# A change to a kernel

A Trainium2 kernel in Tile for eight cores. Each change is traced through the code before it is run; then its result is given, and at the end why.

## The inputs

From the reference program:

~~~python
D_MODEL = 2048
BATCH = 1
SEQ = 512
DEPTH = 1
N_MIXERS = 4
N_HEADS = 16
HEAD_DIM = D_MODEL // N_HEADS
MLA_HEADS = 16
MLA_Q_LORA = 512
MLA_KV_LORA = 512
MLA_NOPE = 128
MLA_ROPE = 64
MLA_V = 128
ROPE_THETA = 10000.0
HGRN_EXPAND = 128
HGRN_HEADS = D_MODEL // HGRN_EXPAND
HGRN_KDIM = HGRN_EXPAND
HGRN_VDIM = D_MODEL // HGRN_HEADS
HGRN_CHUNK = 64
Q_BLOCK = 128
MOBA_BLOCK = 256
MOBA_TOPK = 3
MOBA_Q_CHUNK = 16
D_FF = 4 * D_MODEL
ALPHA = float((2 * DEPTH) ** 0.25)
BETA = float((8 * DEPTH) ** -0.25)
LN_EPS = 1e-5
RMS_EPS = 1e-6
N_MLA_LAYERS = len(range(0, DEPTH, N_MIXERS))
N_HGRN_LAYERS = len(range(1, DEPTH, N_MIXERS))
N_SB_LAYERS = len(range(2, DEPTH, N_MIXERS))
N_MOBA_LAYERS = len(range(3, DEPTH, N_MIXERS))
kernel_name = "hybrid_mla_hgrn2_stickbreak_moba_deepnorm"
F32 = jnp.float32
_drawn_inputs = setup_float32
def setup_float32(seed: int = 0) -> dict:
    key = jax.random.key(0)
    ks = jax.random.split(key, 20)
    def dense(k, shape, fan_in, scale=1.0):
        return jax.random.normal(k, shape, F32) * (scale * fan_in ** -0.5)
    def gain(k, shape):
        return 1.0 + 0.05 * jax.random.normal(k, shape, F32)
    D = D_MODEL
    mla_in_w = MLA_Q_LORA + MLA_KV_LORA + MLA_ROPE
    return {
        "x": jax.random.normal(ks[0], (BATCH, SEQ, D), F32),
        "mla_w_in": dense(ks[1], (N_MLA_LAYERS, D, mla_in_w), D),
        "mla_q_norm": gain(ks[2], (N_MLA_LAYERS, MLA_Q_LORA)),
        "mla_kv_norm": gain(ks[3], (N_MLA_LAYERS, MLA_KV_LORA)),
        "mla_w_uq": dense(ks[4], (N_MLA_LAYERS, MLA_Q_LORA, MLA_HEADS * (MLA_NOPE + MLA_ROPE)), MLA_Q_LORA),
        "mla_w_ukv": dense(ks[5], (N_MLA_LAYERS, MLA_KV_LORA, MLA_HEADS * (MLA_NOPE + MLA_V)), MLA_KV_LORA),
        "mla_w_o": dense(ks[6], (N_MLA_LAYERS, MLA_HEADS * MLA_V, D), MLA_HEADS * MLA_V, BETA),
        "hgrn_w_in": dense(ks[7], (N_HGRN_LAYERS, D, 4 * D), D),
        "hgrn_lb_logits": 0.1 * jax.random.normal(ks[8], (DEPTH, D), F32),
        "hgrn_o_norm": gain(ks[9], (N_HGRN_LAYERS, D)),
        "hgrn_w_o": dense(ks[10], (N_HGRN_LAYERS, D, D), D, BETA),
        "sb_w_in": dense(ks[11], (N_SB_LAYERS, D, 3 * D), D),
        "sb_w_o": dense(ks[12], (N_SB_LAYERS, D, D), D, BETA),
        "moba_w_in": dense(ks[13], (N_MOBA_LAYERS, D, 3 * D), D),
        "moba_w_o": dense(ks[14], (N_MOBA_LAYERS, D, D), D, BETA),
        "ln_g": gain(ks[15], (DEPTH, 2, D)),
        "ln_b": 0.02 * jax.random.normal(ks[16], (DEPTH, 2, D), F32),
        "mlp_w1": dense(ks[17], (DEPTH, D, D_FF), D),
        "mlp_w2": dense(ks[18], (DEPTH, D_FF, D), D_FF, BETA),
    }
def setup_float32(seed=0):
    import zlib
    import numpy as np
    out = dict(_drawn_inputs(seed))
    spreads = {}
    factors = {'mla_q_norm': 8.0, 'mla_kv_norm': 8.0}
    for name, (base, spread) in spreads.items():
        noise = np.random.default_rng([zlib.crc32(name.encode()), seed]).standard_normal(out[name].shape)
        drawn = base * np.exp(spread * noise) if base else spread * noise
        out[name] = __import__('jax').numpy.asarray(drawn.astype(out[name].dtype))
    for name, factor in factors.items():
        out[name] = (out[name] * factor).astype(out[name].dtype)
    return out
def setup_inputs():
    return {k: jnp.asarray(v).astype(jnp.bfloat16) for k, v in setup_float32(0).items()}
~~~

## The kernel

This version passes the check below.

~~~python
from functools import partial
import ml_dtypes
import numpy as np
import concourse.bass as bass
from concourse import mybir
BF = mybir.dt.bfloat16
F32 = mybir.dt.float32
F16 = mybir.dt.float16
ACT = mybir.ActivationFunctionType
ALU = mybir.AluOpType
AX = mybir.AxisListType
ET = mybir.EngineType
G8 = [list(range(8))]
ALPHA = float(2 ** 0.25)
LN_EPS = 1e-5
RMS_EPS = 1e-6
SCALE = float(192 ** -0.5)
CORES = ("core_a", "core_b", "hbm")
def input_shard_spec():
    return {
        "x": (None, "core_a", None),
        "mla_w_uq": (None, None, CORES),
        "mla_w_ukv": (None, None, CORES),
        "mla_w_o": (None, None, CORES),
        "mlp_w1": (None, None, CORES),
        "mlp_w2": (None, CORES, None),
    }
def rope_tables():
    inv = 1.0 / (10000.0 ** (np.arange(0, 64, 2, dtype=np.float32) / np.float32(64)))
    ang = np.arange(512, dtype=np.float32)[:, None] * inv[None, :].astype(np.float32)
    c, s = np.cos(ang).T, np.sin(ang).T
    return c, s
def kernel(tc, ins, outs):
    nc = tc.nc
    out = outs[0]
    x = ins["x"]
    nc.scalar.preload_act_table_set("natural_log_exp_and_others")
    with (
        tc.sbuf_pool(name="w", bufs=1) as wp,
        tc.sbuf_pool(name="t", bufs=2) as tp,
        tc.psum_pool(name="ps", bufs=8) as pp,
    ):
        def bank(dt=F32, n=512):
            return pp.tile([128, n], dt, name="bank", tag="bank")
        def sb(shape, dt, name, tag=None):
            return wp.tile(shape, dt, name=name, **({"tag": tag} if tag else {}))
        pid = nc.sync.partition_id()
        pid_dve = nc.vector.partition_id()
        quarter = pid % 4
        pr = np.arange(128)
        bf = ml_dtypes.bfloat16
        blk_np = ((pr[:, None] // 8 == pr[None, :] // 8) / 2048.0).astype(np.float32)
        sel8_np = (pr[None, :] % 8 == np.arange(8)[:, None]).astype(bf)
        rc, rs = rope_tables()
        tab_np = np.stack([rc, rs], 1).astype(np.float16)
        sign = np.where(pr // 32 % 2 == 0, 1.0, -1.0)
        rep_np = np.stack([np.eye(32)[:, pr % 32], np.eye(32)[:, pr % 32] * sign], 1).astype(np.float16)
        ktab_np = np.stack([a.reshape(2, 16, 2, 2, 128).transpose(4, 2, 0, 3, 1) for a in (rc, rs)], 1).reshape(128, 2, 2, 64).astype(np.float16)
        ones = sb([128, 128], BF, "ones")
        junk = sb([128, 512], BF, "junk")
        nc.vector.memset(junk[:], 0.0)
        nc.vector.memset(ones[:], 1.0)
        ident = sb([128, 128], BF, "ident")
        nc.gpsimd.affine_select(out=ident[:], in_=ones[:], compare_op=ALU.is_equal, fill=0.0, base=0, pattern=[[-1, 128]], channel_multiplier=1)
        permq = sb([128, 128], BF, "permq")
        iv, pv = (a[:].rearrange("p (a s j) -> p a s j", a=2, s=2) for a in (ident, permq))
        mask = sb([128, 128], BF, "mask")
        nc.gpsimd.affine_select(out=mask[:], in_=junk[:, 0:128], compare_op=ALU.is_ge, fill=-1e30, base=0, pattern=[[-1, 128]], channel_multiplier=1)
        xs = [sb([128, 2048], BF, f"x{t}", f"yb{t}") for t in range(2)]
        win = sb([128, 16, 256], BF, "win", "hid")
        wrope = sb([128, 16, 16], BF, "wrope")
        w_in = ins["mla_w_in"][0].rearrange("(k p) c -> p k c", p=128)
        tabd = nc.inline_tensor(tab_np)
        for t in range(2):
            nc.sync.dma_start(out=xs[t][:], in_=x[0, t * 128:(t + 1) * 128, :])
        for i in range(4):
            nc.sync.dma_start(out=win[:, 4 * i:4 * i + 4, :], in_=w_in[:, 4 * i:4 * i + 4, bass.ds(quarter * 256, 256)])
        vec = sb([40, 128], BF, "vec")
        vecO = sb([2, 128], BF, "vecO")
        rows = lambda a: a.rearrange("(k p) -> k p", p=128)
        nc.scalar.dma_start(out=vec[0:4, :], in_=rows(ins["mla_q_norm"][0]))
        nc.scalar.dma_start(out=vec[4:8, :], in_=rows(ins["mla_kv_norm"][0]))
        nc.scalar.dma_start(out=vec[8:24, :], in_=rows(ins["ln_g"][0, 0]))
        nc.scalar.dma_start(out=vec[24:40, :], in_=rows(ins["ln_b"][0, 0]))
        wuq = sb([128, 4, 384], BF, "wuq", "wuq")
        nc.sync.dma_start(out=wuq[:], in_=ins["mla_w_uq"][0].rearrange("(k p) c -> p k c", p=128))
        nc.sync.dma_start(out=wrope[:], in_=w_in[:, :, bass.ds(quarter * 16 + 1024, 16)])
        tab32 = sb([32, 2, 512], F16, "tab32", "obuf")
        nc.sync.dma_start(out=tab32[:], in_=tabd[:])
        ktab = sb([128, 2, 2, 64], F16, "ktab", "rowsT")
        ktabd = nc.inline_tensor(ktab_np)
        nc.sync.dma_start(out=ktab[:], in_=ktabd[:])
        wkv = sb([128, 4, 512], BF, "wkv", "wkv")
        nc.sync.dma_start(out=vecO[:], in_=rows(ins["ln_g"][0, 0])[bass.ds(pid * 2, 2), :])
        def const(shape, dt, name, arr, tag=None):
            t = sb(shape, dt, name, tag)
            d = nc.inline_tensor(arr, name=name + "_d")
            nc.gpsimd.dma_start(out=t[:], in_=d[:])
            return t
        sel8 = const([8, 128], BF, "sel8", sel8_np)
        gbs = sb([8, 4, 256], BF, "gbs")
        for i, n in enumerate(("ln_g", "ln_b")):
            nc.gpsimd.dma_start(out=gbs[:, i::2, :], in_=ins[n][0].rearrange("i (b f) -> b i f", b=8))
        rep = const([32, 2, 128], F16, "rep", rep_np)
        epsr = sb([128, 1], F32, "epsr")
        nc.vector.memset(epsr[:], RMS_EPS)
        epsl = sb([128, 1], F32, "epsl")
        nc.vector.memset(epsl[:], LN_EPS)
        big = sb([128, 4 * 2048], BF, "big")
        ag1 = [big[:, i * 2048:(i + 1) * 2048].bitcast(F16).rearrange("p (r f) -> p r f", r=8) for i in range(2)]
        krw = big[:, 4096:4352].bitcast(F16).rearrange("p (r f) -> p r f", r=8)
        xcT = sb([128, 2, 512], BF, "xcT")
        oT = [[sb([128, 8, 256], BF, f"oT{H}{h}") for h in range(2)] for H in range(2)]
        zTx = [sb([128, 8, 258], BF, f"zT0{c}") for c in range(2)]
        zT = [[a[:, :, 0:256] for a in zTx], [a[:] for a in oT[0]]]
        ob = [zT[t // 2][t % 2] for t in range(4)]
        rq = sb([128, 8, 2], F32, "rq")
        rx = [sb([128, 8, 4], F32, f"rx{H}") for H in range(2)]
        nN = oT[1][0][:, 0:4, :]
        shared = [big[:], xcT[:], rq[:]] + [b[:] for q in oT for b in q] + [a for a in zT[0]] + [b[:] for b in rx]
        wo = sb([128, 16, 256], BF, "wo")
        w1 = sb([128, 16, 1024], BF, "w1")
        w2 = sb([128, 8, 2048], BF, "w2")
        wor = ins["mla_w_o"][0].rearrange("(k p) c -> p k c", p=128)
        w1r = ins["mlp_w1"][0].rearrange("(k p) c -> p k c", p=128)
        w2r = ins["mlp_w2"][0].rearrange("(k p) c -> p k c", p=128)
        with (
            tc.collective(replica_groups=G8, shared_outs=shared, sems=32) as cc,
            tc.manual_schedule(engines={ET.PE, ET.Activation, ET.DVE, ET.Pool, ET.SP}),
        ):
            S = iter(cc.sems)
            def send(dst, src, how, **kw):
                s = next(S)
                inc = cc.remote_dma_broadcast_einops(dst, src, remote_sem=s, **how, **kw)
                return lambda: cc.wait_inc(s, inc, acquire=[dst])
            AG = {"repeat": "R p f -> S p R f"}
            arrive = {}
            def gate(dst, src):
                nc.vector.tensor_copy(dst, src)
            for i in range(2):
                nc.gpsimd.tensor_copy(pv[:, :, i], iv[:, :, 1 - i])
            krz = sb([128, 2, 512], F16, "krz")
            nc.gpsimd.memset(krz[:], 0.0)
            def warm(n):
                b = bank()
                for i in range(n):
                    nc.tensor.matmul(b[:], ones[:, 0:128], junk[:], start=True, stop=True)
            warm(7)
            gbx = sb([128, 4, 256], BF, "gbx")
            def gains2():
                for i in range(2):
                    b = bank()
                    nc.tensor.matmul(b[:], sel8[:], gbs[:, 2 * i:2 * i + 2, :].rearrange("p i f -> p (i f)"), start=True, stop=True)
                    nc.scalar.activation(gbx[:, 2 * i:2 * i + 2, :].rearrange("p i f -> p (i f)"), b[:], ACT.Copy, scale=ALPHA if i == 0 else 1.0)
            xT = sb([128, 16, 256], BF, "xT", "xT2")
            for t in range(2):
                for g in range(2):
                    b = bank(BF, 1024)
                    for i in range(8):
                        nc.tensor.transpose(b[:, i * 128:(i + 1) * 128], xs[t][:, (g * 8 + i) * 128:(g * 8 + i + 1) * 128], ident[:])
                    (nc.vector.tensor_copy if g == 0 else nc.scalar.copy)(
                        xT[:, g * 8:(g + 1) * 8, t * 128:(t + 1) * 128], b[:].rearrange("p (k c) -> p k c", k=8))
            bt = bank(BF, 1024)
            nc.tensor.transpose(bt[:, 0:40], vec[:], ident[0:40, 0:40])
            gv = sb([128, 42], F32, "gv")
            nc.vector.tensor_copy(gv[:, 0:40], bt[:, 0:40])
            for c in range(2):
                nc.vector.tensor_copy(zTx[c][:, :, 256:258].rearrange("p k i -> p i k"), gv[:, 8:40].rearrange("p (i k c) -> p c i k", i=2, c=2)[:, c])
            gains2()
            xo = sb([128, 16, 64], BF, "xo", "xo")
            nc.vector.tensor_copy(xo[:], xT[:, :, bass.ds((pid_dve % 4) * 64, 64)])
            p1 = sb([128, 2, 256], F16, "p1", "p1")
            gown = sb([128, 2], F32, "gown")
            nc.vector.tensor_copy(gown[:], gv[:, bass.ds((pid_dve % 4) * 2, 2)])
            sq = sb([128, 2, 256], BF, "sq", "sq")
            hps = [bank(), bank()]
            def mm1(c, ks):
                for k in ks:
                    nc.tensor.matmul(hps[c][:, 0:256], win[:, k, c * 128:(c + 1) * 128], xT[:, k, :], start=k == 0, stop=k == 15)
            def send_h(c):
                nc.scalar.activation(p1[:, c, :], hps[c][:, 0:256], ACT.Copy, scale=gown[:, c:c + 1])
                arrive["ag1", c] = send(ag1[c], p1[:, c, :], AG)
                nc.scalar.activation(sq[:, c, :], hps[c][:, 0:256], ACT.Square)
            mm1(0, range(0, 8))
            mm1(1, range(0, 4))
            mm1(0, range(8, 16))
            send_h(0)
            mm1(1, range(4, 16))
            send_h(1)
            b = bank()
            for t in range(2):
                for k in range(16):
                    nc.tensor.matmul(b[:, t * 16:(t + 1) * 16], xT[:, k, t * 128:(t + 1) * 128], wrope[:, k, :], start=k == 0, stop=k == 15)
            krp = sb([128, 32], F16, "krp")
            nc.vector.tensor_copy(krp[:], b[:, 0:32])
            arrive["kr"] = send(krw, krp[:], AG)
            for i in range(2):
                nc.gpsimd.tensor_copy(wkv[:, i, 0:1], junk[:, 0:1])
                nc.sync.dma_start(out=wkv[:, i::2, :], in_=ins["mla_w_ukv"][0].rearrange("(k p) c -> p k c", p=128)[:, i::2, :])
            tab = sb([128, 2, 512], F16, "tab", "tab")
            tb = []
            for i in range(2):
                tb.append(bank())
                nc.tensor.matmul(tb[i][:], rep[:, i, :], tab32[:, i, :], start=True, stop=True)
            b = bank()
            for t in range(2):
                for c in range(2):
                    nc.tensor.matmul(b[:, t:t + 1], sq[:, c, t * 128:(t + 1) * 128], ones[:, 0:1], start=c == 0, stop=c == 1)
            ssq = sb([128, 2], F32, "ssq")
            nc.vector.tensor_copy(ssq[:], b[:, 0:2])
            arrive["ssq"] = send(rq[:], ssq[:], AG)
            nc.scalar.copy(tab[:, 0, :], tb[0][:])
            nc.vector.tensor_copy(tab[:, 1, :], tb[1][:])
            def load_w1(ch, i):
                sl = (slice(None), slice(8 * i, 8 * i + 8), slice(ch * 512, ch * 512 + 512))
                nc.sync.dma_start(out=w1[sl], in_=w1r[sl])
            nc.gpsimd.tensor_copy(wo[:, 0, 0:1], junk[:, 0:1])
            for i in range(2):
                nc.sync.dma_start(out=wo[:, 8 * i:8 * i + 8, :], in_=wor[:, 8 * i:8 * i + 8, :])
            wq4 = wuq[:].rearrange("p k (h c) -> p k h c", h=2)
            wqr = sb([128, 4, 2, 64], BF, "wqr")
            nc.vector.tensor_copy(wqr[:], wq4[:, :, :, 128:192])
            bt = bank(BF, 1024)
            nc.tensor.transpose(bt[:, 0:2], vecO[:], ident[0:2, 0:2])
            nc.vector.tensor_copy(gv[:, 40:42], bt[:, 0:2])
            lora = lambda br, k, H: ag1[k % 2][:, H * 4 + br * 2 + k // 2, 0:256]
            qn = sb([128, 2, 512], F16, "qn")
            kn = sb([128, 2, 512], F16, "kn")
            qr = sb([128, 512], F16, "qr")
            vv = sb([128, 4, 256], F16, "vv")
            rst = sb([128, 2, 2, 2], F32, "rst")
            rsq = sb([128, 2, 2], F32, "rsq")
            cols = lambda H: slice(H * 256, H * 256 + 256)
            def token_scales():
                s8 = tp.tile([128, 4, 2], F32, name="s8")
                nc.vector.tensor_tensor(s8[:], rq[:, 0:8:2, :], rq[:, 1:8:2, :], ALU.add)
                nc.scalar.activation(s8[:], s8[:], ACT.Ln, bias=epsr[:], scale=1.0 / 512)
                nc.scalar.activation(rst[:].rearrange("p a b t -> p (a b) t"), s8[:], ACT.Exp, scale=-0.5)
                nc.vector.tensor_scalar(rsq[:], rst[:, :, 0, :], SCALE, None, ALU.mult)
            banks = {}
            def group(key, lhs, rhs, ks):
                if key not in banks:
                    banks[key] = bank()
                for k in ks:
                    nc.tensor.matmul(banks[key][:, 0:256], lhs(k), rhs(k), start=k == 0, stop=k == 3)
            every = (0, 2, 1, 3)
            def q_nope(H, ks=every):
                for h in range(2):
                    group(("qn", H, h), lambda k: wuq[:, k, h * 192:h * 192 + 128], lambda k: lora(0, k, H), ks)
            def q_nope2(H):
                for h in range(2):
                    nc.scalar.copy(qn[:, h, cols(H)], banks["qn", H, h][:, 0:256])
            def q_rope(H, ks=every):
                group(("qr", H), lambda k: wqr[:, k], lambda k: lora(0, k, H), ks)
            def q_rope2(H):
                b = banks["qr", H]
                t1 = tp.tile([128, 256], F32, name="tq0", bufs=1)
                t2 = tp.tile([128, 256], F16, name="tq1", bufs=1)
                nc.vector.tensor_tensor(t2[:], b[:, 0:256], tab[:, 1, cols(H)], ALU.mult)
                nc.vector.tensor_tensor(t1[:], b[:, 0:256], tab[:, 0, cols(H)], ALU.mult)
                banks["tq", H] = t1, t2
            def q_rope3(H):
                t1, t2 = banks["tq", H]
                b = bank()
                nc.tensor.matmul(b[:, 0:256], permq[:], t2[:], start=True, stop=True)
                nc.vector.tensor_tensor(qr[:, cols(H)], b[:, 0:256], t1[:], ALU.add)
            rks = {}
            dgk = {}
            def k_scale(H, eng):
                for t in range(2):
                    dgk[H, t] = tp.tile([128, 128], F16, name="dgk", bufs=4)
                    eng.tensor_scalar(dgk[H, t][:], ident[:], rst[:, H, 1, t:t + 1], None, ALU.mult)
            def k_scale2(H):
                b = bank()
                for t in range(2):
                    nc.tensor.matmul(b[:, t * 128:(t + 1) * 128], ones[:], dgk[H, t][:], start=True, stop=True)
                rks[H] = tp.tile([128, 256], F32, name="rk")
                nc.scalar.copy(rks[H][:], b[:, 0:256])
            def k_nope(H, ks=every):
                for h in range(2):
                    group(("kn", H, h), lambda k: wkv[:, k, h * 256:h * 256 + 128], lambda k: lora(1, k, H), ks)
            def k_nope2(H):
                for h in range(2):
                    nc.vector.tensor_tensor(kn[:, h, cols(H)], banks["kn", H, h][:, 0:256], rks[H][:], ALU.mult)
            rot = {}
            def k_rope(H, eng):
                raw = krw[:, H * 4:H * 4 + 4, :].rearrange("p q c -> p (q c)")
                if H == 0:
                    rot["t"] = sb([128, 2, 2, 64], F32, "kt", "sq")
                    rot["r"] = sb([128, 2, 2, 2, 64], F16, "rot", "p1")
                t = rot["t"]
                raw = raw.rearrange("p (s c) -> p s c", s=2)
                for i in range(2):
                    eng.tensor_tensor(t[:, i], raw, ktab[:, i, H:H + 1, :].to_broadcast([128, 2, 64]), ALU.mult)
                rot[H] = rot["r"][:, H]
                v = lambda a: a.rearrange("p (q t j) -> p t q j", q=2, t=2)
                for i, op in enumerate((ALU.subtract, ALU.add)):
                    for h in range(2):
                        o = rot[H][:, :, h, i * 32:i * 32 + 32].rearrange("p t (q j) -> p t q j", q=2)
                        eng.tensor_tensor(o, v(t[:, 0, i]), v(t[:, 1, 1 - i]), op)
            def k_rope2(H):
                b = bank()
                for t in range(2):
                    nc.tensor.matmul(b[:, t * 128:(t + 1) * 128], rot[H][:, t].rearrange("p h c -> p (h c)"), ident[:], start=True, stop=True)
                for h in range(2):
                    p = slice(h * 64, h * 64 + 64)
                    nc.scalar.copy(krz[p, h, cols(H)], b[p, 0:256])
            def values(H, ts=range(2)):
                for t in ts:
                    b = bank()
                    for k in range(4):
                        nc.tensor.matmul(b[:, 0:256], lora(1, k, H)[:, t * 128:(t + 1) * 128],
                                         wkv[:, k, :].rearrange("p (h s c) -> p s h c", h=2, s=2)[:, 1], start=k == 0, stop=k == 3)
                    nc.scalar.activation(vv[:, H * 2 + t, :], b[:, 0:256], ACT.Copy, scale=rst[:, H, 1, t:t + 1])
            obuf = sb([128, 2, 2, 256], BF, "obuf", "obuf")
            po = {}
            att = {}
            def att1(h, t):
                n = (t + 1) * 128
                H = t // 2
                b = bank()
                nc.tensor.matmul(b[:, 0:n], qn[:, h, t * 128:n], kn[:, h, 0:n], start=True, stop=False)
                nc.tensor.matmul(b[:, t * 128:n], ident[:], mask[:], start=False, stop=False)
                nc.tensor.matmul(b[:, 0:n], qr[:, t * 128:n], krz[:, h, 0:n], start=False, stop=True)
                nm = tp.tile([128, 1], F32, name="nm", bufs=3)
                nc.vector.reduce_max(nm[:], b[:, 0:n], AX.X, negate=True)
                nms = tp.tile([128, 1], F32, name="nms", bufs=3)
                r = rsq[:, H, t % 2:t % 2 + 1]
                nc.vector.tensor_tensor(nms[:], nm[:], r, ALU.mult)
                P = tp.tile([128, 512], F16, name="P", bufs=4)
                l = tp.tile([128, 1], F32, name="l", bufs=4)
                nc.scalar.activation(P[:, 0:n], b[:, 0:n], ACT.Exp, bias=nms[:], scale=r, accum_out=l[:])
                att[h, t] = P, l
            def att_d(h, t):
                P, l = att[h, t]
                rl = tp.tile([128, 1], F32, name="rl", bufs=4)
                nc.vector.reciprocal(rl[:], l[:])
                dg = tp.tile([128, 128], F16, name="dg", bufs=4)
                nc.vector.tensor_scalar(dg[:], ident[:], rl[:], None, ALU.mult)
                att[h, t] = P, dg
            def att2(h, ts, copy):
                b = bank()
                n = 0
                for t in ts:
                    P, dg = att[h, t]
                    for k in range(t + 1):
                        nc.tensor.matmul(b[:, n:n + 128], P[:, k * 128:(k + 1) * 128], dg[:], start=True, stop=True)
                        n += 128
                PT = tp.tile([128, 512], F16, name="PT", bufs=4)
                copy(PT[:, 0:n], b[:, 0:n])
                n = 0
                for t in ts:
                    att[h, t] = PT[:, n:n + (t + 1) * 128]
                    n += (t + 1) * 128
            def att3(h, t):
                PT = att[h, t]
                H = t // 2
                if t % 2 == 0:
                    po[H, h] = bank()
                o = po[H, h][:, (t % 2) * 128:(t % 2) * 128 + 128]
                for k in range(t + 1):
                    nc.tensor.matmul(o, vv[:, k, h * 128:(h + 1) * 128], PT[:, k * 128:(k + 1) * 128], start=k == 0, stop=k == t)
                if t % 2 == 1:
                    (nc.scalar.copy if h else nc.vector.tensor_copy)(obuf[:, H, h, :], po[H, h][:, 0:256])
                    arrive["o", H, h] = send(oT[H][h][:], obuf[:, H, h, :], AG)
            py = {}
            xg = sb([128, 2, 512], F32, "xg")
            def residual1():
                arrive["xc"]()
                for c in range(2):
                    nc.vector.tensor_scalar(xg[:, c, :], xcT[:, c, :], gv[:, 40 + c:41 + c], ALPHA, ALU.mult, ALU.mult)
            def proj(H, h):
                for c in range(2):
                    if h == 0:
                        py[H, c] = bank()
                    for R in range(8):
                        nc.tensor.matmul(py[H, c][:, 0:256], wo[:, 2 * R + h, c * 128:(c + 1) * 128], oT[H][h][:, R, :],
                                         start=h == 0 and R == 0, stop=h == 1 and R == 7)
            zz = sb([128, 4, 2, 512], BF, "zz", "zz")
            zg, z, zs, nn = zz[:, 0], zz[:, 1], zz[:, 2], zz[:, 3].rearrange("p c f -> p (c f)").rearrange("p (t f) -> p t f", t=4)
            st = sb([128, 2, 4], F32, "st")
            def resid(H):
                cols = slice(H * 256, H * 256 + 256)
                for c in range(2):
                    nc.vector.scalar_tensor_tensor(zg[:, c, cols], py[H, c][:, 0:256], gv[:, 40 + c:41 + c], xg[:, c, cols], ALU.mult, ALU.add)
                    arrive["z", H, c] = send(zT[H][c], zg[:, c, cols], AG)
            def resid2(H):
                cols = slice(H * 256, H * 256 + 256)
                for c in range(2):
                    nc.vector.scalar_tensor_tensor(z[:, c, cols], xcT[:, c, cols], ALPHA, py[H, c][:, 0:256], ALU.mult, ALU.add)
                    nc.scalar.activation(zs[:, c, cols], z[:, c, cols], ACT.Square)
            def stats(H):
                b = bank()
                for t in range(2):
                    m = slice(H * 256 + t * 128, H * 256 + t * 128 + 128)
                    for i, src in enumerate((z, zs)):
                        for c in range(2):
                            nc.tensor.matmul(b[:, t * 2 + i:t * 2 + i + 1], src[:, c, m], ones[:, 0:1], start=c == 0, stop=c == 1)
                nc.vector.tensor_copy(st[:, H, :], b[:, 0:4])
                arrive["st", H] = send(rx[H][:], st[:, H, :], AG)
            mr = sb([128, 2, 2, 4], F32, "mr")
            msB = sb([128, 2, 2, 256], F16, "msB", "tab")
            dgm = sb([128, 2, 2, 128], F16, "dgm", "rowsT")
            def stats2(H):
                arrive["st", H]()
                s4 = tp.tile([128, 2, 2], F32, name="s4")
                nc.vector.tensor_reduce(s4[:].rearrange("p a b -> p (a b)"), rx[H][:].rearrange("p r f -> p f r"), AX.X, ALU.add)
                mean = mr[:, H, :, 0]
                nc.vector.tensor_scalar(mean, s4[:, :, 0], 1.0 / 2048, None, ALU.mult)
                m2 = tp.tile([128, 2], F32, name="m2")
                nc.vector.tensor_tensor(m2[:], mean, mean, ALU.mult)
                var = tp.tile([128, 2], F32, name="var")
                nc.vector.scalar_tensor_tensor(var[:], s4[:, :, 1], 1.0 / 2048, m2[:], ALU.mult, ALU.subtract)
                lv = tp.tile([128, 2], F32, name="lv")
                nc.scalar.activation(lv[:], var[:], ACT.Ln, bias=epsl[:])
                nc.scalar.activation(mr[:, H, :, 1], lv[:], ACT.Exp, scale=-0.5)
                nc.scalar.activation(mr[:, H, :, 2], lv[:], ACT.Exp, scale=-1.0)
                nc.scalar.activation(mr[:, H, :, 3], lv[:], ACT.Exp, scale=0.5)
                for t in range(2):
                    for i in range(2):
                        nc.vector.tensor_scalar(dgm[:, i, t, :], ident[:], mr[:, H, t, 3 * i:3 * i + 1], 2.0 * i - 1.0, ALU.mult, ALU.mult)
            def stats3(H):
                b = bank()
                for i in range(2):
                    for t in range(2):
                        nc.tensor.matmul(b[:, i * 256 + t * 128:i * 256 + t * 128 + 128], ones[:], dgm[:, i, t, :], start=True, stop=True)
                nc.scalar.copy(msB[:, H].rearrange("p i c -> p (i c)"), b[:])
            cs = sb([128, 8, 2], F32, "cs")
            hid = sb([128, 8, 512], BF, "hid", "hid")
            pm = {}
            def up(H, g, c, Rs=range(8)):
                fs = range(4 * g, 4 * g + 4)
                n = 258 if H == 0 else 256
                src = zTx[c] if H == 0 else zT[1][c]
                if c == 0:
                    if Rs[0] == 0:
                        for f in fs:
                            pm[H, f] = bank()
                    for R in Rs:
                        for f in fs:
                            nc.tensor.matmul(pm[H, f][:, 0:n], w1[:, 2 * R, f * 128:(f + 1) * 128], src[:, R, :], start=R == 0, stop=False)
                    return
                for f in fs:
                    for R in range(8):
                        nc.tensor.matmul(pm[H, f][:, 0:n], w1[:, 2 * R + 1, f * 128:(f + 1) * 128], src[:, R, :], start=False, stop=R == 7)
                    b = pm[H, f]
                    if H == 0:
                        nc.vector.tensor_copy(cs[:, f, :], b[:, 256:258])
                    t1 = tp.tile([128, 256], F32, name="t1")
                    nc.vector.scalar_tensor_tensor(t1[:], msB[:, H, 0, :], cs[:, f, 0:1], b[:, 0:256], ALU.mult, ALU.add)
                    t2 = tp.tile([128, 256], BF, name="t2")
                    nc.vector.scalar_tensor_tensor(t2[:], msB[:, H, 1, :], cs[:, f, 1:2], t1[:], ALU.mult, ALU.add)
                    rl = tp.tile([128, 256], BF, name="relu", bufs=2)
                    nc.scalar.activation(rl[:], t2[:], ACT.Relu)
                    nc.vector.tensor_tensor(hid[:, f, H * 256:H * 256 + 256], rl[:], rl[:], ALU.mult)
            def normed(H):
                for t in range(2):
                    b = bank(BF, 1024)
                    for c in range(2):
                        nc.tensor.transpose(b[:, c * 128:(c + 1) * 128], z[:, c, H * 256 + t * 128:H * 256 + t * 128 + 128], ident[:])
                    nc.vector.tensor_scalar(nn[:, H * 2 + t, :], b[:, 0:256], mr[:, H, t, 0:1], mr[:, H, t, 1:2], ALU.subtract, ALU.mult)
            ah = sb([128, 4, 256], BF, "ah", "xo")
            def residual2():
                w = send(nN, nn, {"rearrange": "R (S j) t f -> S (j R) t f"})
                w()
                bc = lambda i: gbx[:, i:i + 1, :].to_broadcast([128, 4, 256])
                nc.vector.tensor_tensor(ah[:], nN, bc(0), ALU.mult)
                nc.vector.tensor_tensor(ah[:], ah[:], bc(1), ALU.add)
            ybs = {}
            rbh = [[big[:, t * 2048 + hf * 1024:t * 2048 + hf * 1024 + 1024].rearrange("p (r f) -> p r f", r=8) for hf in range(2)] for t in range(4)]
            rbq = [rbh[3][1].rearrange("p r f -> p (r f)")[:, i * 512:(i + 1) * 512].rearrange("p (r f) -> p r f", r=8) for i in range(2)]
            w2v = w2[:].rearrange("p k (b s f) -> p k s b f", b=8, s=2)
            w2q = w2[:].rearrange("p k (b s q f) -> p k s q b f", b=8, s=2, q=2)
            def down(t, after={}):
                yb = sb([128, 2, 1024], BF, f"yb{t}", ("yb0", "yb1", "xT2")[t % 3])
                s = mr[:, t // 2, t % 2, 2:3]
                how = {"rearrange": "R (S j) (b f) -> S (j b) R f"}
                for c in range(4):
                    hf, bh = c // 2, c % 2
                    fine = t == 3 and hf == 1
                    if fine and bh == 1:
                        for i, (lo, n) in enumerate(((0, 4), (4, 2), (6, 2))):
                            b = bank()
                            for f in range(8):
                                nc.tensor.matmul(b[:, 0:n * 64], hid[:, f, t * 128:(t + 1) * 128], w2q[:, f, 1, 1, lo:lo + n, :], start=f == 0, stop=f == 7)
                            o = yb[:, 1, 512 + lo * 64:512 + lo * 64 + n * 64]
                            if i == 1:
                                nc.vector.tensor_scalar(o, b[:, 0:n * 64], s, None, ALU.mult)
                            else:
                                nc.scalar.activation(o, b[:, 0:n * 64], ACT.Copy, scale=s)
                    else:
                        b = bank()
                        for f in range(8):
                            for g in after.get((c, f), ()):
                                g()
                            w = w2q[:, f, 1, 0] if fine else w2v[:, f, hf, bh * 4:bh * 4 + 4, :]
                            nc.tensor.matmul(b[:], hid[:, f, t * 128:(t + 1) * 128], w, start=f == 0, stop=f == 7)
                        o = yb[:, hf, bh * 512:(bh + 1) * 512]
                        if c % 2 == 0 and not fine:
                            nc.vector.tensor_scalar(o, b[:], s, None, ALU.mult)
                        else:
                            nc.scalar.activation(o, b[:], ACT.Copy, scale=s)
                    if fine:
                        arrive["y", t, 1 + bh] = send(rbq[bh], yb[:, 1, bh * 512:(bh + 1) * 512], how, sizes={"b": 8})
                    elif bh == 1:
                        arrive["y", t, hf] = send(rbh[t][hf], yb[:, hf, :], how, sizes={"b": 8})
            fin = {}
            sqj = sb([128, 128], BF, "sqj")
            def norm2a(t, i):
                arrive["y", t, i]()
                if i == 0:
                    fin[t] = tp.tile([128, 256], F32, name="z2"), tp.tile([128, 3, 2], F32, name="s6")
                z2, s6 = fin[t]
                if t == 3:
                    n = slice(0, 128) if i == 0 else slice(64 + i * 64, 128 + i * 64)
                    m = 128 if i == 0 else 64
                    b = bank()
                    src = rbh[3][0] if i == 0 else rbq[i - 1]
                    for R in range(8):
                        nc.tensor.matmul(b[:, 0:m], ident[:], src[:, R, :], start=R == 0, stop=False)
                    nc.tensor.matmul(b[:, 0:m], ident[:], ah[:, t, n], start=False, stop=True)
                    nc.vector.tensor_scalar(z2[:, n], b[:, 0:m], 0.0, None, ALU.add, ALU.add, accum_out=s6[:, i, 0:1])
                    nc.vector.scalar_tensor_tensor(sqj[:, 0:m], z2[:, n], 1.0, z2[:, n], ALU.mult, ALU.mult, accum_out=s6[:, i, 1:2])
                else:
                    n = slice(i * 128, i * 128 + 128)
                    nc.vector.tensor_reduce(z2[:, n], rbh[t][i].rearrange("p r f -> p f r"), AX.X, ALU.add)
                    nc.vector.scalar_tensor_tensor(z2[:, n], ah[:, t, n], 1.0, z2[:, n], ALU.mult, ALU.add, accum_out=s6[:, i, 0:1])
                    nc.scalar.activation(sqj[:], z2[:, n], ACT.Square, accum_out=s6[:, i, 1:2])
            def norm2b(t):
                z2, s6 = fin[t]
                ms = bank()
                m = 3 if t == 3 else 2
                for i in range(m):
                    nc.tensor.matmul(ms[:, 0:2], blk[:], s6[:, i, :], start=i == 0, stop=i == m - 1)
                nv = tp.tile([128, 1], F32, name="nv")
                nc.vector.tensor_scalar(nv[:], ms[:, 0:1], ms[:, 0:1], ms[:, 1:2], ALU.mult, ALU.subtract)
                lv = tp.tile([128, 1], F32, name="lv2")
                nc.scalar.activation(lv[:], nv[:], ACT.Ln, bias=epsl[:], scale=-1.0)
                nc.vector.scalar_tensor_tensor(z2[:], z2[:], ms[:, 0:1], gbx[:, 2, :], ALU.subtract, ALU.mult)
                rstd = tp.tile([128, 1], F32, name="rstd")
                nc.scalar.activation(rstd[:], lv[:], ACT.Exp, scale=-0.5)
                of = tp.tile([128, 256], BF, name="of")
                nc.vector.scalar_tensor_tensor(of[:], z2[:], rstd[:], gbx[:, 3, :], ALU.mult, ALU.add)
                if t < 3:
                    arrive["out", t] = send(ob[t], of[:], AG)
                else:
                    for i in range(4):
                        p = slice(i * 32, i * 32 + 32)
                        arrive["out", t, i] = send(ob[t][p], of[p], AG)
            def store(t):
                dst = out[0, t * 128:(t + 1) * 128, :].rearrange("(r j) (b f) -> (j b) r f", r=8, b=8)
                if t < 3:
                    arrive["out", t]()
                    nc.sync.dma_start(out=dst, in_=ob[t])
                else:
                    for i in range(4):
                        p = slice(i * 32, i * 32 + 32)
                        arrive["out", t, i]()
                        nc.sync.dma_start(out=dst[p], in_=ob[t][p])
            A = [(0, 0), (0, 1), (1, 0), (1, 1)]
            B = [(0, 2), (1, 2), (0, 3), (1, 3)]
            act, dve = nc.scalar.copy, nc.vector.tensor_copy
            even, odd = (0, 2), (1, 3)
            arrive["ag1", 0]()
            q_nope(0, even)
            q_rope(0, even)
            arrive["kr"]()
            k_rope(0, nc.gpsimd)
            arrive["ssq"]()
            token_scales()
            k_scale(0, nc.vector)
            arrive["ag1", 1]()
            q_rope(0, odd)
            q_nope(0, odd)
            k_scale2(0)
            k_nope(0, even)
            k_rope2(0)
            k_nope(0, odd)
            q_rope2(0)
            q_rope3(0)
            q_nope2(0)
            k_nope2(0)
            arrive["xc"] = send(xcT[:], xo[:], {"rearrange": "R p (S c) m -> S p c (R m)"})
            nc.gpsimd.tensor_copy(w1[:, 0, 0:1], junk[:, 0:1])
            load_w1(0, 0)
            k_rope(1, nc.gpsimd)
            k_scale(1, nc.gpsimd)
            blk = const([128, 128], F32, "blk", blk_np)
            values(0, (0,))
            att1(*A[0])
            att1(*A[1])
            att1(*A[2])
            att1(*A[3])
            values(0, (1,))
            for a in A:
                att_d(*a)
            k_scale2(1)
            k_rope2(1)
            q_nope(1)
            k_nope(1)
            att2(0, (0, 1), act)
            att2(1, (0, 1), dve)
            q_nope2(1)
            k_nope2(1)
            q_rope(1)
            for a in A:
                att3(*a)
            q_rope2(1)
            q_rope3(1)
            gate(w1[:, 8, 0:1], obuf[:, 0, 1, 0:1])
            load_w1(0, 1)
            residual1()
            for a in B:
                att1(*a)
            arrive["o", 0, 0]()
            proj(0, 0)
            arrive["o", 0, 1]()
            proj(0, 1)
            att_d(*B[0])
            att_d(*B[1])
            att_d(*B[2])
            resid(0)
            gate(w1[:, 0, 512:513], zg[:, 1, 255:256])
            load_w1(1, 0)
            att_d(*B[3])
            att2(0, (2,), act)
            att2(1, (2,), dve)
            values(1)
            att2(0, (3,), act)
            att2(1, (3,), dve)
            resid2(0)
            arrive["z", 0, 0]()
            up(0, 0, 0, range(0, 3))
            att3(*B[0])
            att3(*B[2])
            stats(0)
            att3(*B[1])
            att3(*B[3])
            gate(w1[:, 8, 512:513], obuf[:, 1, 1, 0:1])
            load_w1(1, 1)
            up(0, 0, 0, range(3, 8))
            stats2(0)
            arrive["z", 0, 1]()
            stats3(0)
            up(0, 0, 1)
            arrive["o", 1, 0]()
            arrive["o", 1, 1]()
            proj(1, 0)
            proj(1, 1)
            resid(1)
            resid2(1)
            up(0, 1, 0, range(0, 3))
            stats(1)
            gate(w2[:, 0, 0:1], st[:, 1, 0:1])
            for i in range(4):
                nc.sync.dma_start(out=w2[:, 2 * i:2 * i + 2, :], in_=w2r[:, 2 * i:2 * i + 2, :])
            up(0, 1, 0, range(3, 8))
            stats2(1)
            up(0, 1, 1)
            stats3(1)
            arrive["z", 1, 0]()
            up(1, 0, 0)
            normed(0)
            normed(1)
            residual2()
            arrive["z", 1, 1]()
            up(1, 0, 1)
            up(1, 1, 0)
            up(1, 1, 1)
            down(0)
            for t in range(3):
                down(t + 1, {(0, 4): (partial(norm2a, t, 0),), (1, 2): (partial(norm2a, t, 1),), (2, 4): (partial(norm2b, t), partial(store, t))})
            norm2a(3, 0)
            norm2a(3, 1)
            norm2a(3, 2)
            norm2b(3)
            store(3)
~~~

## The check

Each version is built for the chip and then run in the instruction-level simulator with its race detector on. The run must end, and the outputs must be finite and agree with the reference within bounds. A version can fail by a data race, a semaphore race, a deadlock, NaN or inf, wrong values, a read of memory that it has not written, or a refusal by the build. The simulator fills memory that was never written with NaN and refuses most reads of bytes that still belong to an earlier tile. Tile gives a tile its slot at its first write; tiles of one tag take their slots in the order in which the code first writes them, while other ready work may be reordered; a deadlock over slots is found when the kernel is built.

## Change 1, to the kernel above

~~~diff
--- before.py
+++ after.py
@@ -428,7 +428,7 @@
             cs = sb([128, 8, 2], F32, "cs")
             hid = sb([128, 8, 512], BF, "hid", "hid")
             pm = {}
-            def up(H, g, c, Rs=range(8)):
+            def up(H, g, c, Rs=range(8), hook=None):
                 fs = range(4 * g, 4 * g + 4)
                 n = 258 if H == 0 else 256
                 src = zTx[c] if H == 0 else zT[1][c]
@@ -443,6 +443,8 @@
                 for f in fs:
                     for R in range(8):
                         nc.tensor.matmul(pm[H, f][:, 0:n], w1[:, 2 * R + 1, f * 128:(f + 1) * 128], src[:, R, :], start=False, stop=R == 7)
+                    if hook and f == fs[1]:
+                        hook()
                     b = pm[H, f]
                     if H == 0:
                         nc.vector.tensor_copy(cs[:, f, :], b[:, 256:258])
@@ -592,26 +594,27 @@
             att1(*A[2])
             att1(*A[3])
             values(0, (1,))
+            k_scale2(1)
+            k_rope2(1)
+            q_rope(1)
+            q_rope2(1)
             for a in A:
                 att_d(*a)
-            k_scale2(1)
-            k_rope2(1)
             q_nope(1)
+            q_rope3(1)
             k_nope(1)
             att2(0, (0, 1), act)
             att2(1, (0, 1), dve)
             q_nope2(1)
             k_nope2(1)
-            q_rope(1)
             for a in A:
                 att3(*a)
-            q_rope2(1)
-            q_rope3(1)
             gate(w1[:, 8, 0:1], obuf[:, 0, 1, 0:1])
             load_w1(0, 1)
             residual1()
             for a in B:
                 att1(*a)
+            values(1, (0,))
             arrive["o", 0, 0]()
             proj(0, 0)
             arrive["o", 0, 1]()
@@ -625,7 +628,7 @@
             att_d(*B[3])
             att2(0, (2,), act)
             att2(1, (2,), dve)
-            values(1)
+            values(1, (1,))
             att2(0, (3,), act)
             att2(1, (3,), dve)
             resid2(0)
@@ -641,23 +644,21 @@
             up(0, 0, 0, range(3, 8))
             stats2(0)
             arrive["z", 0, 1]()
-            stats3(0)
-            up(0, 0, 1)
+            up(0, 0, 1, hook=partial(stats3, 0))
             arrive["o", 1, 0]()
             arrive["o", 1, 1]()
             proj(1, 0)
             proj(1, 1)
             resid(1)
             resid2(1)
-            up(0, 1, 0, range(0, 3))
+            up(0, 1, 0, range(0, 5))
             stats(1)
             gate(w2[:, 0, 0:1], st[:, 1, 0:1])
             for i in range(4):
                 nc.sync.dma_start(out=w2[:, 2 * i:2 * i + 2, :], in_=w2r[:, 2 * i:2 * i + 2, :])
-            up(0, 1, 0, range(3, 8))
+            up(0, 1, 0, range(5, 8))
             stats2(1)
-            up(0, 1, 1)
-            stats3(1)
+            up(0, 1, 1, hook=partial(stats3, 1))
             arrive["z", 1, 0]()
             up(1, 0, 0)
             normed(0)
~~~

### Trace

1. The diff, hunk by hunk.
 - `up` gains `hook=None`; no buffer.
 - In the `c == 1` branch of `up`, `hook()` runs when `f == fs[1]`, after that f's matmuls and before `b = pm[H, f]`. It touches whatever the hook touches.
 - In the first attention part, `k_scale2(1)`, `k_rope2(1)`, `q_rope(1)` and `q_rope2(1)` move before the `att_d` loop. `q_rope3(1)` moves between `q_nope(1)` and `k_nope(1)`. Touched: PSUM tag `bank`, `krz`, `qr`, `tq0`/`tq1`, `rk`.
 - `values(1)` splits into `values(1, (0,))` after `att1` over B and `values(1, (1,))` at the old place: `vv[:, 2]`, `vv[:, 3]`, one bank each.
 - `stats3(0)` leaves its own line and becomes the hook of `up(0, 0, 1)`: `msB[:, 0]`, `dgm`, one bank.
 - `up(0, 1, 0)` is split 0..4 and 5..7 instead of 0..2 and 3..7, around `stats(1)` and the `w2` loads.
 - `stats3(1)` becomes the hook of `up(0, 1, 1)`: `msB[:, 1]`.

2. The moved rope work. Does `q_rope(1)` have its inputs? `lora(0, k, 1)` reads `ag1[0]` and `ag1[1]`; both `arrive["ag1", 0]()` and `arrive["ag1", 1]()` stand earlier. `wqr` and `tab` are written in the setup part. `q_rope2(1)` writes `tq0` and `tq1`, each `bufs=1`; the H=0 tiles were last read in `q_rope3(0)`, which precedes. `q_rope3(1)` writes `qr[:, 256:512]`. The four `att1` calls on A read `qr[:, 0:128]` or `qr[:, 128:256]`, and B reads columns 256 up, after the write. Inputs and readers are in order.

3. `k_scale2(1)` needs `dgk[1, 0]` and `dgk[1, 1]`. `k_scale(1, nc.gpsimd)` is above it, and `rst` was written in `token_scales`. `k_rope2(1)` reads `rot[1]`, made by `k_rope(1, nc.gpsimd)`, also above. It writes `krz[p, h, 256:512]`, while A reads `krz[:, h, 0:n]` with n at most 256. Closed.

4. Banks there: can nine be live? The `qn`, `qr` and `kn` banks of H=0 are read out by `k_nope2(0)`. From `k_scale2(1)`, each `b` is copied out in its own function. `qr` of H=1 is held from `q_rope(1)` to the two multiplies in `q_rope2(1)`. Then `qn` takes two, `q_rope3(1)` one that is added out at once, and `kn` two, with one for each `att2`. The peak is about 2+2+2 = 6 of 8, so no slot cycle.

5. `values(1, (0,))`. It reads `lora(1, k, 1)`, `wkv` and `rst[:, 1, 1, 0:1]`, all earlier. It writes `vv[:, 2, :]`; A's `att3` reads `vv[:, k]` for k up to 1. `att3` on (0, 2) reads k = 0..2 and on (0, 3) k = 0..3, both after `values(1, (1,))`. The bank is read by the `ACT.Copy` in the same call, before `py` is allocated. Nothing lost.

6. The split of `up(0, 1, 0)`. `range(0, 5)` has `Rs[0]` = 0, so four banks are made for f = 4..7, with `start` at R=0. `range(5, 8)` has `Rs[0]` = 5, so none are made. R = 0..7 is covered once. Live banks at `stats(1)`: the four `pm`, one for `stats`, and `py[1, c]` already read by `resid2(1)`. At most 7.

7. The hook of `up(0, 0, 1)`. Is `msB[:, 0]` written before each reader? The writer is only `nc.scalar.copy(msB[:, H].rearrange("p i c -> p (i c)"), b[:])` in `stats3`. The readers are `nc.vector.scalar_tensor_tensor(t1[:], msB[:, H, 0, :], ...)` and the `t2` line with `msB[:, H, 1, :]`, in the same loop over f. With g=0, `fs` is 0, 1, 2, 3 and `fs[1]` is 1.
 - Trip f=0: eight matmuls on `pm[0, 0]`; `f == fs[1]` is 0 == 1, false, so no hook. Then `cs[:, 0, :]` is copied and `t1` is formed from `msB[:, 0, 0, :]`. At this point in the trace no instruction has written `msB` at all.
 - Trip f=1: eight matmuls, then `stats3(0)` runs: bank, four matmuls on `dgm`, ACT copy to `msB[:, 0]`. Only after that does f=1's eviction read `msB`.
 - Trips f=2 and f=3 read the written values.
 So f=0 reads `msB` ahead of its first write.

8. Could dependency tracking put the write first anyway? Dependencies come from the order of traced accesses: the f=0 read precedes the copy, so the edge is write-after-read, making the copy wait for the read. `manual_schedule` lists PE, Activation, DVE, Pool and SP and leaves program order standing. Nothing turns this read into a reader of the later copy.

9. What would the read see? `msB = sb([128, 2, 2, 256], F16, "msB", "tab")` shares tag `tab` in a `bufs=1` pool with `tab` ([128, 2, 512] F16, 2048 bytes per partition, as is `msB`). `msB` gets the slot at its first write, in the hook. Until then the bytes belong to `tab`, last read in `q_rope2(1)`. The f=0 read is therefore of a tile with no written bytes, in bytes holding the rope table. No earlier write under the name `msB` exists; the removed `stats3(0)` line was the only one.

10. The other hook. `up(0, 1, 1, hook=partial(stats3, 1))`: `fs` is 4..7, the hook runs at f=5 and writes `msB[:, 1]`. Readers inside this `up` have H=0 and use `msB[:, 0]`. The first reader of `msB[:, 1]` is `up(1, 0, 1)`, later. `dgm` was refilled by `stats2(1)` before it, after `stats3(0)` had read it. Banks: four `pm` plus one. This one closes.

11. Weighing. The rope moves, the values split and the R split keep every write ahead of its reader and at most 7 banks live. The fault is in step 7: the f=0 eviction of `up(0, 0, 1)` reads `msB` before `stats3(0)` writes it, on every schedule. No cycle arises, since that read does not wait on the later copy, and wrong numbers or NaN would be downstream of that read. The forecast is a refused read of unwritten bytes that still belong to `tab`.

Verdict before the run: it reads memory that it has not written, or goes out of bounds (chance of passing: 3 in 100).

### Result

The version read memory that it had not written, or went out of bounds.

~~~text
concourse.bass_interp.WorkerFailure: Worker process crashed during simulation: 2 (exit code 1), 4 (exit code 1), 5 (exit code 1), 6 (exit code 1), 7 (exit code 1), 8 (exit code 1)
Worker 2 raised RuntimeError: Attempt to read data for sbuf tensor msB_362 (id: 63) accessed memory that's potentially conflicting with
- tab_328 (line 46, id: 49)
(The other workers' errors are in this exception's `raised`, and on stderr.)
~~~

## Trying a fix

Steps 7 and 9 found this. Worker 2's refused read of msB_362 (id 63) is the f=0 eviction before the hook; tab_328 (id 49, line 46) is the earlier tile on their shared slot. The hook has to run after the first f's matmuls, ahead of its eviction: `fs[0]`.

~~~diff
--- before.py
+++ after.py
@@ -444,5 +444,5 @@
                     for R in range(8):
                         nc.tensor.matmul(pm[H, f][:, 0:n], w1[:, 2 * R + 1, f * 128:(f + 1) * 128], src[:, R, :], start=False, stop=R == 7)
-                    if hook and f == fs[1]:
+                    if hook and f == fs[0]:
                         hook()
                     b = pm[H, f]
~~~

The copy into `msB[:, 0]` now precedes all four evictions of `up(0, 0, 1)` and still follows the last read of `tab` in `q_rope2(1)`. In `up(0, 1, 1)` the hook fills `msB[:, 1]` before `up(1, 0, 1)`. At either hook four `pm` banks and one more are live, of eight. `stats2(1)` refills `dgm` only after `stats3(0)`. The moved rope and values work could hide a second fault, but its readers and slots close, so a pass is expected. Chance of passing: 94 in 100.

The patched version passed the check.

The run confirms that `msB` is now written before each of its readers, and that the moved rope work, the split of `values(1)` and the split of `up(0, 1, 0)` pass together; it was not run on a chip, and no hunk was tested alone. The patch cures the fault. It gives up eight matmuls, those of `fs[1]`, ahead of each `stats3`, also in `up(0, 1, 1)`, which did not need it.

## Why change 1 failed

The deciding rule is that a write traced after a read cannot feed it: Tile orders the pair as write after read. The failure follows from that order in the code and from the check's refusal of bytes that an earlier tile still owns. Before the change `stats3(0)` stood ahead of the whole call `up(0, 0, 1)`, and that alone protected the eviction of f = 0.

A chip would be harmed too: by the code's order, the first hidden block of tokens 0 to 255 would take its mean and deviation terms from rope table bytes or whatever lay there (not run).

The trace in hindsight. The forecast was right. Step 7 decided it, by running trips f = 0 and f = 1 by hand, and step 9 foresaw the pair of tiles in the message. Both hold. The "At most 7" of step 6 is a true but loose bound: the four `pm` and the one of `stats` make 5, and 7 also counts the two `py` that the step itself calls already read. The "at most 7 banks live" of step 11 is loose in the same way. The result settles the doubt of step 8: nothing put the write ahead of the read. The slot and bank doubts of steps 4, 6 and 10 are answered by the patched version, which keeps those moves and both hooks, each one trip earlier.

To carry over. When a producer is moved into a consumer loop as a hook fired at a later trip, check that the earlier trips do not already read what it writes, above all where the tile shares a one-slot tag with an older tile.
